# A change to a kernel

A Trainium2 kernel in Tile. Each change is traced through the code before it is run; then its result is given, and at the end why.

## The inputs

From the reference program:

~~~python
D_MODEL = 1024
BATCH = 1
SEQ = 1024
DEPTH = 1
CTX_LEN = 256
GRID_W = 64
EPS = 1e-6
HG_HEADS = 4
HG_DK = 128
HG_DV = 128
HG_KEY_WIDTH = HG_HEADS * HG_DK
HG_WIDTH = HG_HEADS * HG_DV
HG_CHUNK = 16
CM_CHUNK = 128
CM_GROUPS = 4
CM_WIDTH = 512
CM_GROUP_DIM = CM_WIDTH // CM_GROUPS
ROWS_PER_CHUNK = CM_CHUNK // GRID_W
SPLIT_IDX = (HG_KEY_WIDTH, 2 * HG_KEY_WIDTH, 3 * HG_KEY_WIDTH, 3 * HG_KEY_WIDTH + HG_WIDTH,
             3 * HG_KEY_WIDTH + 2 * HG_WIDTH, 3 * HG_KEY_WIDTH + 2 * HG_WIDTH + 2 * CM_WIDTH)
D_IN = 3 * HG_KEY_WIDTH + 2 * HG_WIDTH + 2 * CM_WIDTH + 2 * D_MODEL
N_EXPERTS = 64
TOP_K = 8
N_EXPERT_GROUPS = 8
TOPK_GROUPS = 4
D_EXPERT = 256
D_SHARED = 256
ROUTED_SCALE = 2.5
MOE_BLOCK = 256
kernel_name = 'hybrid_hgrn2_chunkmlp_moe_prefix_dit'
_drawn_inputs = setup_inputs
def setup_inputs(seed: int = 0) -> dict:
    key = jax.random.key(seed)
    ks = jax.random.split(key, 26)
    def nrm(k, shape, scale):
        return jax.random.normal(k, shape, jnp.float32) * scale
    def gain(k, shape):
        return 1.0 + nrm(k, shape, 0.05)
    D = D_MODEL
    return {
        'x': nrm(ks[0], (BATCH, SEQ, D), 1.0),
        'c': nrm(ks[1], (BATCH, D), 1.0),
        'ctx': nrm(ks[2], (BATCH, CTX_LEN, D), 1.0),
        'c_ctx': nrm(ks[3], (D,), 1.0),
        'w_ada': nrm(ks[4], (DEPTH, D, 6 * D), 0.5 * D ** -0.5),
        'b_ada': nrm(ks[5], (DEPTH, 6 * D), 0.02),
        'g_pre_mix': gain(ks[6], (DEPTH, D)),
        'g_post_mix': gain(ks[7], (DEPTH, D)),
        'g_pre_ffn': gain(ks[8], (DEPTH, D)),
        'g_post_ffn': gain(ks[9], (DEPTH, D)),
        'w_in': nrm(ks[10], (DEPTH, D, D_IN), D ** -0.5),
        'lb_logits': nrm(ks[11], (2, DEPTH + 1, HG_KEY_WIDTH), 0.1),
        'g_hgrn_out': gain(ks[12], (DEPTH, HG_DV)),
        'cm_ln_g': gain(ks[13], (DEPTH, CM_WIDTH)),
        'cm_ln_b': nrm(ks[14], (DEPTH, CM_WIDTH), 0.02),
        'w_spatial': nrm(ks[15], (DEPTH, CM_GROUPS, CM_CHUNK, CM_CHUNK), CM_CHUNK ** -0.5),
        'b_spatial': 1.0 + nrm(ks[16], (DEPTH, CM_CHUNK, CM_GROUPS), 0.1),
        'w_branch_a': nrm(ks[17], (DEPTH, HG_WIDTH, D), HG_WIDTH ** -0.5),
        'w_branch_b': nrm(ks[18], (DEPTH, CM_WIDTH, D), CM_WIDTH ** -0.5),
        'w_out': nrm(ks[19], (DEPTH, D, D), D ** -0.5),
        'w_router': nrm(ks[20], (DEPTH, D, N_EXPERTS), D ** -0.5),
        'b_router': nrm(ks[21], (DEPTH, N_EXPERTS), 0.01),
        'w_expert_gu': nrm(ks[22], (DEPTH, N_EXPERTS, D, 2 * D_EXPERT), D ** -0.5),
        'w_expert_down': nrm(ks[23], (DEPTH, N_EXPERTS, D_EXPERT, D), D_EXPERT ** -0.5),
        'w_shared_gu': nrm(ks[24], (DEPTH, D, 2 * D_SHARED), D ** -0.5),
        'w_shared_down': nrm(ks[25], (DEPTH, D_SHARED, D), D_SHARED ** -0.5),
    }
def setup_inputs(seed=0):
    import zlib
    import numpy as np
    out = dict(_drawn_inputs(seed))
    spreads = {}
    factors = {'ctx': 8.0, 'c_ctx': 8.0, 'g_post_ffn': 3.779, 'lb_logits': 6.965, 'cm_ln_b': 4.69}
    for name, (base, spread) in spreads.items():
        noise = np.random.default_rng([zlib.crc32(name.encode()), seed]).standard_normal(out[name].shape)
        drawn = base * np.exp(spread * noise) if base else spread * noise
        out[name] = jnp.asarray(drawn.astype(out[name].dtype))
    for name, factor in factors.items():
        out[name] = (out[name] * factor).astype(out[name].dtype)
    return out
~~~

## The kernel

This version passes the check below. Parts that the changes do not touch are left out, as marked.

~~~python
from contextlib import ExitStack
import concourse.bass as bass
import concourse.tile as tile
from concourse import mybir
from concourse.bass import ds
from concourse.masks import make_identity
from concourse._compat import with_exitstack
F32 = mybir.dt.float32
F32R = mybir.dt.float32r
F16 = mybir.dt.float16
BF16 = mybir.dt.bfloat16
I32 = mybir.dt.int32
AF = mybir.ActivationFunctionType
OP = mybir.AluOpType
AX = mybir.AxisListType
PSUM = bass.MemoryType.PSUM
DRAM = bass.MemoryType.DRAM
P = 128
D = 1024
T = 1024
L = 256
NH = 4
KB = D // P
EPS = 1e-6
NE = 64
STEPS = (64, 64, 64, 63, 60, 53, 46, 39, 33, 28, 19, 15, 12, 10, 7, 7, 3, 3, 3, 2, 2, 1, 1, 1)
# ... lines 27 to 38 stand in the diff
    def dump(name, ap, idx=None):
        if dbg and name in dbg:
            d = dbg[name]
            SP.dma_start(d if idx is None else d[idx], ap)
    cp = ctx.enter_context(tc.tile_pool(name="const", bufs=1))
    wp = ctx.enter_context(tc.tile_pool(name="pass", bufs=1))
    ph1 = ExitStack()
    c1 = ph1.enter_context(tc.tile_pool(name="const1", bufs=1))
    ident = cp.tile([P, P], F32, name="ident")
    make_identity(nc, ident)
    ones = cp.tile([P, P], F32, name="ones")
    V.memset(ones, 1.0)
    smask = c1.tile([P, 512], F32, name="smask")
    V.memset(smask, 1.0)
    V.memset(smask[:, 0:512:16], 0.0)
    smask8 = c1.tile([P, 32], F32, name="smask8")
    V.memset(smask8, 1.0)
    V.memset(smask8[:, 0:32:8], 0.0)
    triF = c1.tile([P, P], I32, name="triF")
    lowS = c1.tile([P, P], I32, name="lowS")
    eye32 = c1.tile([P, 32], I32, name="eye32")
# ... lines 60 to 63 left out
    st_ = wp.tile([P, 3 * P], F32, name="setup", tag="y", bufs=2)
    if True:
        G.iota(pI[:, 0:1], [[0, 1]], base=0, channel_multiplier=1)
        G.iota(colI, [[1, P]], base=0, channel_multiplier=0)
# ... lines 68 to 74 left out
        V.tensor_scalar(c16i, colI, 4, None, op0=OP.arith_shift_right)
# ... lines 76 to 78 left out
        V.tensor_tensor(ge, ge, c16, op=OP.mult)
# ... lines 80 to 82 left out
        V.tensor_scalar(eye32, colF[:, 0:32], pF[:, 2:3], None, op0=OP.is_equal)
    vt = c1.tile([P, 64], F32, name="vt")
    scl = c1.tile([P, KB, 2], F32, name="scl")
    A1 = c1.tile([P, KB, 2], F32, name="A1")
    B1 = c1.tile([P, KB, 2], F32, name="B1")
    lbp = c1.tile([P, 8], F32, name="lbp")
    lbm = c1.tile([P, 8], F32, name="lbm")
    gout = c1.tile([P, 1], F32, name="gout")
    def rsqrt(pool, ss, n, mul, nm):
        v = pool.tile([P, n], F32, name=f"rv{nm}", tag="rv", bufs=3)
        i = pool.tile([P, n], I32, name=f"ri{nm}", tag="ri", bufs=3)
        y = pool.tile([P, n], F32, name=f"ry{nm}", tag="ry", bufs=4)
        t = pool.tile([P, n], F32, name=f"rt{nm}", tag="rt", bufs=3)
        V.tensor_scalar(v, ss, mul, EPS, op0=OP.mult, op1=OP.add)
        V.tensor_scalar(i, v.bitcast(I32), 1, None, op0=OP.arith_shift_right)
        V.tensor_scalar(y.bitcast(I32), i, -1.0, float(0x5F3759DF), op0=OP.mult, op1=OP.add)
        for _ in range(3):
            V.tensor_tensor(t, y, y, op=OP.mult)
            V.scalar_tensor_tensor(t, t, -0.5, v, op0=OP.mult, op1=OP.mult)
            V.scalar_tensor_tensor(y, t, 1.5, y, op0=OP.add, op1=OP.mult)
        return y
    def split(h, l, src, heng="act"):
        if heng == "act":
            A.copy(h, src)
        else:
            V.tensor_copy(h, src)
        V.tensor_sub(l, src, h.bitcast(F32))
    def mm3(ps, terms):
        n = len(terms)
        for i, (ah, al, bh, bl) in enumerate(terms):
            TE.matmul(ps, ah, bh, start=(i == 0), stop=False)
            TE.matmul(ps, ah, bl, start=False, stop=False)
            last = TE.matmul(ps, al, bh, start=False, stop=(i == n - 1))
        return last
    pp = ph1.enter_context(tc.tile_pool(name="p1", bufs=1))
    psp = ph1.enter_context(tc.tile_pool(name="ps1", bufs=1, space=PSUM))
    NT2 = 39
    N4 = 2
    def t2(nm, shape=(P, 512), dt=F32):
        return pp.tile(list(shape), dt, name=nm, tag="t2", bufs=NT2)
    def er(nm, dt=F32):
        return wp.tile([P, 2, 512], dt, name=nm, tag="er", bufs=8)
    def pj(nm, n=512, dt=F32):
        return pp.tile([P, n], dt, name=nm, tag="pj", bufs=17)
    def sm(nm, n):
        return pp.tile([P, n], F32, name=nm, tag="sm", bufs=8)
    def pmm(nm, shape=(P, 512)):
        return psp.tile(list(shape), F32, name=nm, tag="mm", bufs=4)
    def ptr(nm, shape=(P, 512)):
# ... lines 132 to 155 stand in the diff
        for i in range(nt):
# ... lines 157 to 218 stand in the diff
            raw = pp.tile([P, 2, 512], F32, name=f"wr{nm}{kp}", tag="wr", bufs=3)
            SP.dma_start(raw, w_in[kp * 256:(kp + 1) * 256, col:col + 512].rearrange("(k p) f -> p k f", p=P))
            for j in range(2):
                h, l = al(f"w{nm}h{kp}{j}", dt=F32R), al(f"w{nm}l{kp}{j}", dt=F32R)
# ... lines 223 to 228 stand in the diff
        if si == 0:
            hs = [t[:, i] for t in (er(f"hh{sn}{k}", F32R) for k in range(KB // 2)) for i in range(2)]
            ls = [t[:, i] for t in (er(f"hl{sn}{k}", F32R) for k in range(KB // 2)) for i in range(2)]
        elif si == 1:
            hs = [t2(f"hh{sn}{k}", dt=F32R) for k in range(KB)]
            ls = [t2(f"hl{sn}{k}", dt=F32R) for k in range(KB)]
        else:
            hs2 = [t2(f"hh{sn}{k}", (P, 2, 256), F32R) for k in range(KB // 2)]
            ls2 = [t2(f"hl{sn}{k}", (P, 2, 256), F32R) for k in range(KB // 2)]
            hs = [hs2[k // 2][:, k % 2] for k in range(KB)]
# ... lines 239 to 285 stand in the diff
        h = pp.tile([P, nk, P], F32R, name=f"wh{nm}", tag="wh", bufs=2)
        l = wp.tile([P, nk, P], F32R, name=f"wl{nm}", tag="y", bufs=2)
        split(h, l, raw)
        return h, l
    def tokrows(w, si, i, nm):
        ps = pmm(f"ps{nm}")
        for k in range(KB):
            tokpart(ps, w, si, i, k)
        return ps
    def featrows(hw, si, nm):
        n = 512 if si < 2 else 256
# ... lines 297 to 317 stand in the diff
    V.tensor_tensor(lmv, lbv[:, :, 0, :], lbv[:, :, 1, :], op=OP.max)
    le = t2("le", (P, 2, 8))
    for b in range(2):
        V.tensor_tensor(le[:, b].rearrange("p (a k) -> p a k", a=2), lbv[:, :, b, :], lmv, op=OP.subtract)
    A.activation(le, le, AF.Exp)
    V.tensor_tensor(lm, le[:, 0], le[:, 1], op=OP.add)
    V.reciprocal(lm, lm)
    V.tensor_tensor(lbp, le[:, 0], lm, op=OP.mult)
    V.tensor_scalar(lbm, lbp, -1.0, 1.0, op0=OP.mult, op1=OP.add)
    def load_v(h):
        r = []
        for si in (0, 1):
            t = pp.tile([P, 4, P], F32, name=f"vh{h}{si}", tag="v", bufs=4)
            SP.dma_start(t, vsp[si * 512:si * 512 + 512, h * P:(h + 1) * P].rearrange("(b p) e -> p b e", p=P))
            r += [t[:, b] for b in range(4)]
        return r
    def proj(h):
        r = {}
        for nm, col in (("f0", C_FF), ("f1", C_FB), ("q", C_Q)):
            hw = narrow(w_in, col + h * P, f"{nm}{h}")
            for si in (0, 1):
                z = pj(f"{nm}{h}{si}")
                A.copy(z, featrows(hw, si, f"{nm}{h}{si}"))
                r[nm, si] = z
        return r
    def sigmoids(h, r):
        for si in (0, 1):
            for d in range(2):
                z = r[f"f{d}", si]
                m = pj(f"m{h}{d}{si}")
                A.activation(m, z, AF.Sigmoid, scale=-1.0)
                A.activation(z, z, AF.Sigmoid)
                r[f"f{d}", si] = (z, m)
        for si in (0, 1):
            e = t2(f"sq{h}{si}")
            last = A.activation(e, r["q", si], AF.Sigmoid)
            V.tensor_tensor(r["q", si], r["q", si], e, op=OP.mult)
        marks["sig"] = last.ins
    def bc16(ap):
        return ap
    def gates(hs, d, si, sp, sm, q):
        n = 512
        nsb, nch = n // P, n // 16
        nm = f"{hs[0]}{d}{si}"
        w = n // len(hs)
        sub = [(slice(i * w, i * w + w), slice(d * 4 + h, d * 4 + h + 1)) for i, h in enumerate(hs)]
        for cs, ix in sub:
            A.activation(sp[:, cs], sp[:, cs], AF.Ln, bias=lbp[:, ix], scale=lbm[:, ix])
# ... lines 366 to 371 left out
        last, mid = (15, 7) if d == 0 else (0, 8)
        c3 = ch(cc)
        Tl = c3[:, :, last]
        X = pp.tile([P, 4 * nch + nsb], F32, name=f"X{nm}", tag="X", bufs=8)
        In = pp.tile([P, nch], F32, name=f"In{nm}", tag="In", bufs=2)
        if d == 0:
            V.tensor_tensor_scan(In, smask8[:, 0:nch], Tl, 0.0, op0=OP.mult, op1=OP.add)
        else:
            V.tensor_tensor_scan(In[:, ::-1], smask8[:, 0:nch], c3[:, ::-1, last], 0.0, op0=OP.mult, op1=OP.add)
# ... lines 381 to 385 left out
        V.tensor_tensor(b8(FK), tot.unsqueeze(2).broadcast_to((P, nsb, 8)), In8, op=OP.subtract)
# ... lines 387 to 389 left out
        if need:
            V.tensor_tensor(FQ, In, Tl, op=OP.subtract)
            p3 = In8[:, :, 3 if d == 0 else 4].unsqueeze(2).broadcast_to((P, nsb, 4))
            kh = slice(0, 4) if d == 0 else slice(4, 8)
            qh = slice(4, 8) if d == 0 else slice(0, 4)
# ... lines 395 to 398 left out
            T4 = c3.rearrange("p (s c) j -> p s c j", c=4)[:, :, 1:3, last]
# ... lines 400 to 406 left out
        V.tensor_tensor(ch(e), bc(Tl), c3, op=OP.subtract)
        A.activation(e, e, AF.Exp)
        for cs, ix in sub:
            V.scalar_tensor_tensor(e[:, cs], sm[:, cs], lbm[:, ix], e[:, cs], op0=OP.mult, op1=OP.mult)
        ke = e
        r = dict(ke=ke, tot=Xt, FK=bc(FK), FQ=bc(FQ))
        if need:
# ... lines 414 to 416 left out
            A.activation(kd, dm, AF.Exp, scale=-1.0)
            A.activation(dm, dm, AF.Exp)
            marks["exp"] = A.activation(cc, cc, AF.Exp).ins
            V.scalar_tensor_tensor(kd, sm, lbm[:, sub[0][1]], kd, op0=OP.mult, op1=OP.mult)
# ... lines 421 to 440 left out
    def kTrans(h, d, si, g):
        nsb = 4
        pt = ptr(f"pk{h}{d}{si}")
        for s in range(nsb):
            TE.transpose(pt[:, s * P:(s + 1) * P], g["ke"][:, s * P:(s + 1) * P], ident)
        kt = t2(f"kt{h}{d}{si}", (P, nsb * P))
        A.copy(kt, pt[:, 0:nsb * P])
        return kt
    def scores(h, si, gf, gb):
        at = phg(f"at{h}{si}")
        dp = phg(f"dp{h}{si}", (P, 2, 4, 32))
        for s in range(4):
# ... lines 453 to 455 left out
            for g in (0, 64):
                a, b = o + g, o + g + 32
                TE.matmul(at[g:g + 32, b:b + 32], gf["w32"][:, a:a + 32], gf["w32"][:, b:b + 32], start=True, stop=True,
                          tile_position=(0, g))
                TE.matmul(at[g + 32:g + 64, a:a + 32], gb["w32"][:, b:b + 32], gb["w32"][:, a:a + 32], start=True,
                          stop=True, tile_position=(0, g + 32))
            for b in range(4):
                r, a = 32 * b, o + 32 * b
                TE.matmul(at[r:r + 32, a + 16:a + 32], gf["ke"][:, a:a + 32], gf["qe"][:, a + 16:a + 32], start=True,
                          stop=True, tile_position=(0, r))
                TE.matmul(at[r:r + 32, a:a + 16], gb["ke"][:, a:a + 32], gb["qe"][:, a:a + 16], start=True, stop=True,
                          tile_position=(0, r))
                TE.matmul(dp[r:r + 32, 0, s], gf["kd"][:, a:a + 32], gf["qd"][:, a:a + 32], start=True, stop=True,
                          tile_position=(0, r))
                TE.matmul(dp[r:r + 32, 1, s], gb["kd"][:, a:a + 32], gb["qd"][:, a:a + 32], start=True, stop=True,
                          tile_position=(0, r))
        at_s = t2(f"ats{h}{si}")
        A.copy(at_s, at)
        dg = t2(f"dg{h}{si}", (P, 2, 4, 32))
        G.memset(dg[:, 0], 0.0)
        e4 = eye32.unsqueeze(1).broadcast_to((P, 4, 32))
        V.copy_predicated(dg[:, 0], e4, dp[:, 1])
        V.tensor_tensor(dg[:, 0], dg[:, 0], dp[:, 0], op=OP.add)
        A.copy(dg[:, 1], dp[:, 1])
# ... lines 480 to 485 left out
    asp = dr.tile([512, T], F32, name="asp")
    def hgrn(h, pr):
        g, kt = {}, {}
        hs = slice(h * P, (h + 1) * P)
        vh = load_v(h)
        ats = []
        for si in range(2):
            for d in range(2):
                g[d, si] = gates([h], d, si, *pr[f"f{d}", si], pr["q", si])
            ats.append(scores(h, si, g[0, si], g[1, si]))
# ... lines 496 to 499 left out
        for d in range(2):
# ... lines 501 to 508 left out
            for (si, b), (so, bo) in zip(lat[:-1], lat[1:]):
                pu = ptr(f"pu{h}{d}{si}{b}", (P, P))
# ... lines 511 to 514 left out
        for si in range(2):
            po = phg(f"po{h}{si}")
            for b in range(4):
                bs = slice(b * P, (b + 1) * P)
# ... lines 519 to 521 left out
            on = t2(f"on{h}{si}")
            ss = pp.tile([P, 4], F32, name=f"hss{h}{si}", tag="hss", bufs=2)
            for b in range(4):
                bs = slice(b * P, (b + 1) * P)
                A.activation(on[:, bs], po[:, bs], AF.Square, accum_out=ss[:, b:b + 1])
            rs = rsqrt(pp, ss, 4, 1.0 / P, f"h{h}{si}")
            for b in range(4):
                bs = slice(b * P, (b + 1) * P)
                V.tensor_scalar(on[:, bs], po[:, bs], rs[:, b:b + 1], None, op0=OP.mult)
            pt = ptr(f"pa{h}{si}")
            for b in range(4):
                bs = slice(b * P, (b + 1) * P)
                TE.transpose(pt[:, bs], on[:, bs], ident)
            A.activation(on, pt, AF.Copy, scale=gout)
            marks["asp"] = SP.dma_start(asp[hs, si * 512:si * 512 + 512], on)
    s_ctx = {}
    zc = {}
    def context_proj():
        for d in range(2):
            for hp in range(2):
                z = pj(f"zc{d}{hp}")
                for j in range(2):
                    hw = narrow(w_in, (C_FF, C_FB)[d] + (hp * 2 + j) * P, f"c{d}{hp}{j}")
                    A.copy(z[:, j * 256:j * 256 + 256], featrows(hw, 2, f"c{d}{hp}{j}"))
                zc[d, hp] = z
    def context_sig():
        for k, z in zc.items():
            m = pj(f"mc{k[0]}{k[1]}")
            A.activation(m, z, AF.Sigmoid, scale=-1.0)
            A.activation(z, z, AF.Sigmoid)
            zc[k] = (z, m)
    def context():
        vc = []
        for b in range(2):
            t = t2(f"vc{b}")
            SP.dma_start(t, vsp[T + b * P:T + b * P + P, :])
            vc.append(t)
        for (d, hp), (z, m) in zc.items():
# ... lines 560 to 562 left out
            for j in range(2):
                h = hp * 2 + j
                st = pp.tile([P, P], F32, name=f"sx{h}{d}", tag="sx", bufs=8)
# ... lines 566 to 576 left out
    def spatial():
# ... lines 578 to 598 left out
        for si in range(2):
            for i in range(4):
                ps = tokrows(wv, si, i, f"cv{si}{i}")
# ... lines 602 to 607 left out
                rs = rsqrt(pp, ag[:, 1:2], 1, 1.0, f"l{si}{i}")
                V.tensor_scalar(va, va, ag[:, 0:1], rs, op0=OP.subtract, op1=OP.mult)
                vn.append(va)
        for g in range(4):
            hw = narrow(w_in, C_U + g * P, f"u{g}")
            for si in range(2):
# ... lines 614 to 620 left out
                ps = featrows(hw, si, f"u{g}{si}")
# ... lines 622 to 645 left out
        V.tensor_tensor(g_, g_, e, op=OP.mult)
        V.tensor_tensor(a, a, g_, op=OP.mult)
# ... lines 648 to 651 left out
    def branch_b():
        for j in range(KB):
            wg = narrow(w_in, C_GB + j * P, f"gb{j}")
            wb = narrow(wbb, j * P, f"bb{j}", 4)
            for si in range(2):
                ps = featrows(wg, si, f"gb{j}{si}")
# ... lines 658 to 666 left out
    def wo_part(k):
        raw = pp.tile([P, 2, 512], F32, name=f"wro{k}", tag="wr", bufs=3)
        SP.dma_start(raw, w_out[k * P:(k + 1) * P, :].rearrange("p (h f) -> p h f", h=2))
        hs = []
        for hf in range(2):
# ... lines 672 to 676 left out
    def branch_a():
        mk = marks["ysp", 7].ins
        for j in range(KB):
            wa = narrow(wba, j * P, f"ba{j}", 4)
# ... lines 681 to 701 left out
    def ada_rows(ms):
        for m in ms:
# ... lines 704 to 712 left out
            ps = ptr(f"pad{m}")
            TE.matmul(ps, ones, acc, start=True, stop=True)
            bb = pp.tile([P, 512], F32, name=f"bad{m}", tag="bb", bufs=1)
# ... lines 716 to 734 left out
    def choose(i, s_, r):
# ... lines 736 to 740 left out
        V.tensor_tensor(sel, s_, brb, op=OP.add)
        g3 = lambda a, n: a.rearrange("p (g j) -> p g j", j=n)
        s8 = g3(sel, 8)
        hi, lo = g3(cut(32), 4), g3(cut(32), 4)
# ... lines 745 to 758 left out
        V.tensor_tensor(gm, gr, gs, op=OP.not_equal)
# ... lines 760 to 768 left out
        V.tensor_scalar(s_, s_, wsum, 2.5, op0=OP.mult, op1=OP.mult)
# ... lines 770 to 772 left out
        si, b = i // 4, i % 4
        bs = slice(b * P, (b + 1) * P)
        ps = [pmm(f"po{i}{hf}") for hf in range(2)]
        for hf in range(2):
            mm3(ps[hf], [(yT[k, si][0][:, bs], yT[k, si][1][:, bs]) + wo[k][hf] for k in range(KB)])
        s2 = pp.tile([P, 2], F32, name=f"ys{i}", tag="ys", bufs=2)
        sq = pp.tile([P, 512], F32, name=f"ysq{i}", tag="go", bufs=2)
        for hf in range(2):
            A.activation(sq, ps[hf], AF.Square, accum_out=s2[:, hf:hf + 1])
        V.tensor_tensor(s2[:, 0:1], s2[:, 0:1], s2[:, 1:2], op=OP.add)
        rs = rsqrt(pp, s2[:, 0:1], 1, 1.0 / D, f"y{i}")
        x1 = al(i)
        for hf in range(2):
# ... lines 786 to 795 left out
        for hf in range(2):
            A.activation(sq, x1[hf], AF.Square, accum_out=s3[:, hf:hf + 1])
        V.tensor_tensor(s3[:, 0:1], s3[:, 0:1], s3[:, 1:2], op=OP.add)
        rs = rsqrt(pool, s3[:, 0:1], 1, 1.0 / D, f"z{i}")
        for hf in range(2):
# ... lines 801 to 806 left out
        for hf in range(2):
# ... lines 808 to 820 left out
                    r = pp.tile([P, D], F32, name=f"arow{i}", tag="wr", bufs=3)
# ... lines 822 to 848 left out
        for dst, steps, f, unit in ((capc, STEPS, OP.is_lt, 16.0), (basc, TSTEPS, OP.min, 128.0)):
# ... lines 850 to 875 left out
    ep = ex.enter_context(tc.tile_pool(name="ex", bufs=1, reuse_waits="tile"))
    eps = ex.enter_context(tc.tile_pool(name="eps", bufs=1, space=PSUM, reuse_waits="tile"))
# ... lines 878 to 897 left out
    class Weights:
        def __init__(self, gu, down, nm):
            self.gu, self.down, self.nm = gu, down, nm
            self.raw, self.g, self.d, self.nload = [], [], {}, 0
        def load(self, n=6, q=SP):
            for kp in range(self.nload, min(self.nload + n, 6)):
                raw = wp.tile([P, 2, 512], F32, name=f"er{self.nm}{kp}", tag="er", bufs=8)
                if kp < 4:
                    last = q.dma_start(raw, self.gu(kp * 256, 256).rearrange("o (k p) f -> p (o k) f", p=P))
                else:
                    last = q.dma_start(raw, self.down((kp - 4) * P, P).rearrange("o p (h f) -> p (o h) f", h=2))
# ... lines 909 to 911 left out
        def split(self, n=6):
            for _ in range(min(n, len(self.raw))):
                kp, raw = self.raw.pop(0)
                h = ep.tile([P, 2, 512], F32R, name=f"eh{self.nm}{kp}", tag="eh", bufs=12)
                l = ep.tile([P, 2, 512], F32R, name=f"el{self.nm}{kp}", tag="el", bufs=12)
                split(h, l, raw)
                for j in range(2):
                    if kp < 4:
                        self.g.append((h[:, j], l[:, j]))
                    else:
                        self.d[kp - 4, j] = (h[:, j], l[:, j])
# ... lines 923 to 925 left out
    def rows_in(gx, R, off, x2, nm):
        n = 4 if R > 64 else 8
        for k0 in range(0, KB, n):
            pt = epst(f"px{nm}{k0}")
            for k in range(n):
                TE.transpose(pt[:, k * R:(k + 1) * R], gx[0:R, (k0 + k) * P:(k0 + k + 1) * P], ident[0:R, 0:R])
            ks = slice(k0, k0 + n)
# ... lines 933 to 950 left out
    def unit_in(gs_, rows, slot, nm):
# ... lines 952 to 955 left out
        def tile_in(j):
            gx, R, wt = gs_[j], rows[j][1], wts[j]
            rows_in(gx, R, j * P, x2, f"{nm}{j}")
            if wt is not None:
                wj = ep.tile([P, NE], F32, name=f"wj{nm}{j}", tag="wj", bufs=2)
                sl = slot if isinstance(slot, float) else slot[0:R]
                V.scalar_tensor_tensor(wj[0:R], rank[0:R], sl, gx[0:R, D:HX], op0=OP.is_equal, op1=OP.mult,
                                       accum_out=wt[0:R])
        tile_in(0)
        return C, x2, wts, (lambda: tile_in(1)) if len(rows) > 1 else None
    def unit_up(u, wg, nm, mid=None):
# ... lines 967 to 981 left out
        for b in range(4):
            fs = slice(b * P, (b + 1) * P)
# ... lines 984 to 998 left out
    def unit_act(u, a, nm):
        C = u[0]
        if C <= P:
            pt = epst(f"pt{nm}")
# ... lines 1003 to 1031 left out
    for s in order:
        first = sum(ntile[:s])
        rows = [(idx[:, first + j:first + j + 1], min(P, ncap[s] - j * P)) for j in range(ntile[s])]
        if P < ncap[s] < 2 * P:
            units.append((s, rows, float(s), f"{s}_"))
        else:
            units += [(s, [r], float(s), f"{s}_{j}") for j, r in enumerate(rows)]
    sw_ = Weights(lambda r, n: w_shared_gu[0:1, r:r + n, :], lambda r, n: w_shared_down[0:1, r:r + n, :], "s")
    G.dma_start(sx0, h2x[0:P, 0:D])
    sw_.load(q=G)
    scr = ep.tile([P, NSCR], F32, name="scr")
    gxs += [ep.tile([P, HX], F32, name=f"gx{i}") for i in range(NG)]
    for t in gxs:
        G.memset(t, 0.0)
    weights = {"s": sw_}
    seq = ["s"] + order
    def reserve(s):
        with tc.issue_after(marks[f"{seq[max(seq.index(s) - 2, 0)]}"]):
            reg = SP.value_load(eid[0:1, s:s + 1], min_val=0, max_val=NE - 1)
        weights[s] = dyn_expert(reg, f"{s}")
    def advance(s, n):
# ... lines 1053 to 1055 left out
        w.split(n)
# ... lines 1057 to 1065 left out
    def step(n):
# ... lines 1067 to 1071 left out
        if n < len(units):
            s, rows, slot, nm = units[n]
            us[n] = unit_in(fetched.pop(n), rows, slot, nm)
        advance(nx, 2)
        def mid(m=n - 2):
            if m >= 0:
                ta[m] = unit_act(us[m], pa.pop(m), units[m][3])
# ... lines 1079 to 1081 left out
        if 0 <= n - 1 < len(units):
            s, _, _, nm = units[n - 1]
            pa[n - 1] = unit_up(us[n - 1], weights[s].g, nm, mid)
        elif n >= 2:
            mid()
        if n >= 2:
            s, rows, _, nm = units[n - 2]
            unit_down(rows, ta.pop(n - 2), weights[s].d, us.pop(n - 2)[2], nm)
        advance(nx, 2)
    views, used = {}, [0]
    def rtile(nm, shape, dt=F32, tag=None):
# ... lines 1093 to 1114 left out
    ch6 = ep.tile([P, 512], F32, name="ch6", tag="el", bufs=12)
    r7 = ep.tile([P, 2, 512], F32, name="r7", tag="eh", bufs=12)
    wr7 = r7[:, 0].rearrange("p (k e) -> p k e", k=KB)
    G.dma_start(wr7, w_router[0].rearrange("(k p) e -> p k e", p=P))
    f7 = ep.tile([P, 2, 512], F32, name="f7", tag="el", bufs=12)
    step(0)
    sw_.split()
    step(1)
    step(2)
    out_h2(7, x1_7, ep, f7[:, 0])
# ... lines 1125 to 1129 left out
    V.tensor_scalar(tid, tid, 1.0, None, op0=OP.add)
    coi = rtile("coi", (P, NTT), I32)
    cof = rtile("cof", (P, NTT), F16)
    G.iota(coi, [[1, NTT]], base=0, channel_multiplier=0)
    A.copy(cof, coi)
# ... lines 1135 to 1142 left out
    TE.matmul(pos, ust, mbf, start=True, stop=False)
# ... lines 1144 to 1158 left out
    V.tensor_scalar(rd, ident[0:NE, 0:NE], rc, None, op0=OP.mult)
# ... lines 1160 to 1167 left out
    TE.matmul(pei, ebc, psl, start=True, stop=True)
# ... lines 1169 to 1174 left out
    TE.matmul(pcap, capb, psl, start=True, stop=True)
    TE.matmul(pbas, basb, psl, start=True, stop=True)
    bas, cap = rtile("bas", (P, NE)), rtile("cap", (P, NE))
    V.tensor_copy(cap, pcap)
    A.copy(bas, pbas)
    ov, ovi, nb, ob = rtile("ov", (P, NE)), rtile("ovi", (P, NE), I32), rtile("nb", (P, NE)), rtile("ob", (P, NE))
    V.tensor_tensor(ov, cnt, cap, op=OP.subtract)
    V.tensor_scalar(ovi, ov, 0.0, 127.0, op0=OP.max, op1=OP.add)
    V.tensor_scalar(ovi, ovi, 7, None, op0=OP.arith_shift_right)
    V.tensor_copy(nb, ovi)
    V.tensor_tensor_scan(ob, one_r, nb, 0.0, op0=OP.mult, op1=OP.add)
    V.tensor_copy(novi[:, 0:1], ob[:, NE - 1:NE])
    V.tensor_tensor(ob, ob, nb, op=OP.subtract)
    jmp = rtile("jmp", (P, NE))
    V.tensor_scalar(jmp, ob, 128.0, float(NT_STATIC * 128), op0=OP.mult, op1=OP.add)
    V.tensor_tensor(jmp, jmp, cap, op=OP.subtract)
    V.tensor_tensor(jmp, jmp, bas, op=OP.subtract)
    bt = lambda a: a.unsqueeze(1).broadcast_to((P, KB, NE))
    V.tensor_tensor(dst, pos, bt(cap), op=OP.is_ge)
    V.tensor_tensor(dst, dst, bt(jmp), op=OP.mult)
    V.tensor_tensor(dst, dst, bt(bas), op=OP.add)
    V.scalar_tensor_tensor(dst, pos, 1.0, dst, op0=OP.add, op1=OP.add)
    V.tensor_tensor(dst, dst, mbf, op=OP.mult)
# ... lines 1198 to 1203 left out
    V.tensor_scalar(d2, di, 7, None, op0=OP.arith_shift_right)
    V.tensor_copy(da, d2)
    V.tensor_scalar(d2, di, 127, None, op0=OP.bitwise_and)
# ... lines 1207 to 1209 left out
    def tokens(js):
        with tc.issue_after(marks["down"].ins):
# ... lines 1212 to 1215 left out
    for i in range(KB):
        oa = ep.tile([P, 8, NTT], F16, name=f"oa{i}", tag="eh", bufs=12)
        ob_ = ep.tile([P, 8, P], F16, name=f"ob{i}", tag="el", bufs=12)
        for k in range(8):
            j = slice(i * 8 + k, i * 8 + k + 1)
            V.tensor_scalar(oa[:, k], cof, da[:, j], tid[:, i:i + 1], op0=OP.is_equal, op1=OP.mult)
            V.tensor_scalar(ob_[:, k], cof[:, 0:P], db[:, j], None, op0=OP.is_equal)
        hot.append((oa, ob_))
        if i % 2:
            step(3 + i // 2)
            tokens({5: range(4), 7: range(4, 6)}.get(i, ()))
# ... lines 1227 to 1229 left out
    V.tensor_scalar(dmy, pF[:, 0:1], float(T + 1), None, op0=OP.add)
    emp = rtile("emp", (P, NTT), tag="coi")
    V.tensor_scalar(emp, pix, 0.0, dmy, op0=OP.is_equal, op1=OP.mult)
# ... lines 1233 to 1243 left out
    V.tensor_tensor(jg, jg, jl, op=OP.mult)
    poe = pos[:, 0, 0:NOV]
    TE.matmul(poe, ebc, jg, start=True, stop=True)
# ... lines 1247 to 1250 left out
    TE.matmul(pos_, rbc, jg, start=True, stop=True)
    V.tensor_copy(ovs, pos_)
    dump("idx", idx)
    dump("eid", eid)
    dump("novi", novi)
    gxs += [scr[:, i * HX:(i + 1) * HX] for i in range(2)]
    for t in gxs[NG:]:
        G.memset(t, 0.0)
    for n in range(8, len(units) + 2):
        step(n)
    x1s = [ep.tile([P, D], F32, name=f"fx{i}", tag="eh" if i < 4 else "el", bufs=12) for i in range(8)]
    g2 = wp.tile([P, D], F32, name="g2", tag="y", bufs=2)
    for i in range(8):
        SP.dma_start(x1s[i], x1d[i * P:(i + 1) * P])
    arow_load(g2, 3)
    nov = nc.values_load(novi[0:1, 0:1], min_val=0, max_val=NOV)
    with tc.For_i(0, nov, 1) as it:
        reg = SP.value_load(ove[0:1, ds(it, 1)], min_val=0, max_val=NE - 1)
        w = dyn_expert(reg, "o")
        w.load()
        w.split()
        ic = ep.tile([P, 1], I32, name="ic")
        V.tensor_copy(ic, idx[:, ds(it + NT_STATIC, 1)])
        so = ep.tile([P, 1], F32, name="so")
        V.tensor_copy(so, ovs[:, ds(it, 1)])
        rows = [(ic, P)]
        u = unit_in(unit_fetch(rows, so), rows, so, "o")
        unit_down(rows, unit_act(u, unit_up(u, w.g, "o"), "o"), w.d, u[2], "o")
    fs = [ep.tile([P, D], F32, name=f"f{i}", tag="eh" if i < 4 else "el", bufs=12) for i in range(8)]
    fsq = ep.tile([P, KB], F32, name="fsq")
# ... lines 1281 to 1296 stand in the diff
        "w_out", "w_router", "b_router", "w_expert_gu", "w_expert_down", "w_shared_gu", "w_shared_down"]
def kernel(**inputs):
    import numpy as _np
    import concourse.bacc as _bacc
    from concourse.bass_utils import run_bass_kernel_spmd as _run
    nc = _bacc.Bacc("TRN2", target_bir_lowering=False, num_devices=1)
    arrays, args = {}, []
    for name in _INS:
        a = _np.ascontiguousarray(inputs[name])
        arrays[f"in_{name}_dram"] = a
        args.append(nc.dram_tensor(f"in_{name}_dram", a.shape, mybir.dt.from_np(a.dtype), kind="ExternalInput").ap())
    args.append(nc.dram_tensor("out_0_dram", (1, T, D), F32, kind="ExternalOutput").ap())
    with tile.TileContext(nc) as tc:
        layer(tc, *args)
    r = _run(nc, [arrays], core_ids=[0])
    return r.results[0]["out_0_dram"]
~~~

## The check

Each version is built for the chip and then run in the instruction-level simulator with its race detector on. The run must end, and the outputs must be finite and agree with the reference within bounds. A version can fail by a data race, a semaphore race, a deadlock, NaN or inf, wrong values, a read of memory that it has not written, or a refusal by the build. The simulator fills memory that was never written with NaN and refuses most reads of bytes that still belong to an earlier tile. Tile gives a tile its slot at its first write; tiles of one tag take their slots in the order in which the code first writes them, while other ready work may be reordered; a deadlock over slots is found when the kernel is built.

## Change 1, to the kernel above

~~~diff
--- before.py
+++ after.py
@@ -27,12 +27,29 @@
 TSTEPS = STEPS[::8]
 NT_STATIC = sum(TSTEPS)
 C_Q, C_FF, C_FB, C_I, C_G, C_U, C_V, C_GA, C_GB = 0, 512, 1024, 1536, 2048, 2560, 3072, 3584, 4608
+class InOrder:
+    def __init__(self, tc, eng):
+        self.tc, self.eng, self.on, self.last = tc, eng, False, None
+    def __getattr__(self, name):
+        f = getattr(self.eng, name)
+        if not self.on:
+            return f
+        def call(*a, **k):
+            with self.tc.issue_after(self.last) if self.last is not None else ExitStack():
+                i = f(*a, **k)
+            self.last = i.ins
+            return i
+        return call
 @with_exitstack
 def layer(ctx: ExitStack, tc, x, c, cx, c_ctx, w_ada, b_ada, g_pre_mix, g_post_mix, g_pre_ffn, g_post_ffn, w_in,
           lb_logits, g_hgrn_out, cm_ln_g, cm_ln_b, w_spatial, b_spatial, w_branch_a, w_branch_b,
           w_out, w_router, b_router, w_expert_gu, w_expert_down, w_shared_gu, w_shared_down, out, dbg=None):
     nc = tc.nc
-    V, A, G, TE, SP = nc.vector, nc.scalar, nc.gpsimd, nc.tensor, nc.sync
+    G = nc.gpsimd
+    V, A, TE, SP = (InOrder(tc, e) for e in (nc.vector, nc.scalar, nc.tensor, nc.sync))
+    def in_order(on, *engines):
+        for e in engines:
+            e.on, e.last = on, None
     x, cx = x[0], cx[0]
     w_ada, w_in, w_out = w_ada[0], w_in[0], w_out[0]
     wba, wbb = w_branch_a[0], w_branch_b[0]
@@ -132,24 +149,9 @@
         return psp.tile(list(shape), F32, name=nm, tag="tr", bufs=2)
     def phg(nm, shape=(P, 512)):
         return psp.tile(list(shape), F32, name=nm, tag="hg", bufs=2)
-    crow = t2("crow", (16, P))
-    SP.dma_start(crow[0:8], c.rearrange("o (k p) -> (o k) p", p=P))
-    A.dma_start(crow[8:16], c_ctx.rearrange("(k p) -> k p", p=P))
-    vrow = t2("vrow", (48, P))
-    A.dma_start(vrow[0:8], g_pre_mix.rearrange("o (k p) -> (o k) p", p=P))
-    A.dma_start(vrow[8:24], b_ada[:, 0:2048].rearrange("o (k p) -> (o k) p", p=P))
-    A.dma_start(vrow[24:40], lb_logits.rearrange("a b (k p) -> (a b k) p", p=P))
-    A.dma_start(vrow[40:44], cm_ln_g.rearrange("o (k p) -> (o k) p", p=P))
-    A.dma_start(vrow[44:48], cm_ln_b.rearrange("o (k p) -> (o k) p", p=P))
-    A.dma_start(gout, g_hgrn_out.rearrange("o p -> p o"))
-    pc = ptr("pc", (P, 16))
-    TE.transpose(pc, crow, ident[0:16, 0:16])
-    sg_ = t2("sg_", (P, 16))
-    A.activation(sg_, pc, AF.Sigmoid)
-    V.tensor_tensor(scl.rearrange("p k s -> p s k"), pc.rearrange("p (s k) -> p s k", s=2),
-                    sg_.rearrange("p (s k) -> p s k", s=2), op=OP.mult)
     marks = {}
     SEG = [("a", x, 0, 4, 0), ("b", x, 512, 4, 0), ("c", cx, 0, 2, 1)]
+    in_order(True, V, A, TE, SP)
     def seg_load(si, q, al):
         sn, src, r0, nt, s = SEG[si]
         xt = [al(f"x{sn}{i}") for i in range(nt)]
@@ -157,62 +159,52 @@
             for hf in range(2):
                 (q or (A, SP)[hf]).dma_start(xt[i][hf], src[r0 + i * P:r0 + (i + 1) * P, hf * 512:(hf + 1) * 512])
         return xt
+    sums = {}
+    def seg_squares(si, xt, i):
+        sn = SEG[si][0]
+        if i == 0:
+            sums[si] = sm(f"ss{sn}", 4)
+        sq = t2(f"sq{sn}{i}")
+        s2 = sm(f"s2{sn}{i}", 2)
+        for hf in range(2):
+            A.activation(sq, xt[i][hf], AF.Square, accum_out=s2[:, hf:hf + 1])
+        V.tensor_tensor(sums[si][:, i:i + 1], s2[:, 0:1], s2[:, 1:2], op=OP.add)
     def seg_norm(si, xt):
         sn, src, r0, nt, s = SEG[si]
-        ss = sm(f"ss{sn}", 4)
-        for i in range(nt):
-            sq = t2(f"sq{sn}{i}")
-            s2 = sm(f"s2{sn}{i}", 2)
-            for hf in range(2):
-                A.activation(sq, xt[i][hf], AF.Square, accum_out=s2[:, hf:hf + 1])
-            V.tensor_tensor(ss[:, i:i + 1], s2[:, 0:1], s2[:, 1:2], op=OP.add)
-        rs = rsqrt(pp, ss[:, 0:nt], nt, 1.0 / D, f"x{sn}")
+        rs = rsqrt(pp, sums[si][:, 0:nt], nt, 1.0 / D, f"x{sn}")
         for i in range(nt):
             for hf in range(2):
-                marks["norm"] = V.tensor_scalar(xt[i][hf], xt[i][hf], rs[:, i:i + 1], None, op0=OP.mult)
+                V.tensor_scalar(xt[i][hf], xt[i][hf], rs[:, i:i + 1], None, op0=OP.mult)
+            yield
     def two(tag, bufs):
         def al(nm):
             t = (wp if tag == "y" else pp).tile([P, 2, 512], F32, name=nm, tag=tag, bufs=bufs)
             return [t[:, 0], t[:, 1]]
         return al
+    crow = t2("crow", (16, P))
+    SP.dma_start(crow[0:8], c.rearrange("o (k p) -> (o k) p", p=P))
+    A.dma_start(crow[8:16], c_ctx.rearrange("(k p) -> k p", p=P))
     xt0 = seg_load(0, None, lambda nm: [t2(nm + "l"), t2(nm + "h")])
-    seg_norm(0, xt0)
-    scl32 = c1.tile([P, KB, 32], F32, name="scl32")
-    V.memset(scl32, 0.0)
-    V.tensor_copy(scl32[:, :, 0:2], scl)
-    sel2 = c1.tile([P, 2], F32, name="sel2")
-    V.tensor_copy(sel2, eye32[:, 0:2])
-    def ada_first(m, fill=iter(())):
-        ps = phg(f"pad_{m}")
-        for k0 in (0, 4):
-            was = [(t2 if m == 1 else pj)(f"wa{m}{k}") for k in range(k0, k0 + 4)]
-            for g in range(4):
-                last = SP.dma_start(was[g], w_ada[(k0 + g) * P:(k0 + g + 1) * P, m * 512:(m + 1) * 512])
-            for _ in range(4):
-                next(fill, None)
-            mm = None
-            for g in (3, 0, 1, 2):
-                with tc.issue_after(mm.ins) if mm else ExitStack():
-                    i = TE.matmul(ps[32 * g:32 * g + 32], scl32[:, k0 + g], was[g], start=(k0 == 0), stop=(k0 == 4),
-                                  tile_position=(0, 32 * g))
-                mm = mm or i
-        mrow = t2(f"mrow{m}")
-        V.tensor_copy(mrow, ps)
-        pada = ptr(f"pada{m}", (P, 4, 2))
-        for j in range(4):
-            TE.matmul(pada[:, j], mrow[:, j * P:(j + 1) * P], sel2, start=True, stop=True)
-        n = m * 4
-        for s in range(2):
-            if m < 2:
-                V.tensor_tensor(B1[:, n:n + 4, s], pada[:, :, s], vt[:, 24 + n:28 + n], op=OP.add)
-            else:
-                V.tensor_tensor(A1[:, n - 8:n - 4, s], pada[:, :, s], vt[:, 24 + n:28 + n], op=OP.add)
-                V.tensor_tensor(A1[:, n - 8:n - 4, s], A1[:, n - 8:n - 4, s], vt[:, 8 + n:12 + n], op=OP.mult)
-        return last.ins
-    pv = ptr("pv", (P, 48))
-    TE.transpose(pv, vrow, ident[0:48, 0:48])
-    V.tensor_copy(vt[:, 16:64], pv)
-    V.tensor_scalar(vt[:, 32:40], vt[:, 32:40], 1.0, None, op0=OP.add)
+    vrow = t2("vrow", (48, P))
+    vecs = [(vrow[0:8], g_pre_mix.rearrange("o (k p) -> (o k) p", p=P)),
+            (vrow[8:24], b_ada[:, 0:2048].rearrange("o (k p) -> (o k) p", p=P)),
+            (vrow[24:40], lb_logits.rearrange("a b (k p) -> (a b k) p", p=P)),
+            (vrow[40:44], cm_ln_g.rearrange("o (k p) -> (o k) p", p=P)),
+            (vrow[44:48], cm_ln_b.rearrange("o (k p) -> (o k) p", p=P)),
+            (gout, g_hgrn_out.rearrange("o p -> p o"))]
+    wat = {}
+    def ada_load(m):
+        for k in range(KB):
+            wat[m, k] = (t2 if m == 1 else pj)(f"wa{m}{k}")
+            SP.dma_start(wat[m, k], w_ada[k * P:(k + 1) * P, m * 512:(m + 1) * 512])
+            if m == 0 and k in (1, 2, 3, 5, 6, 7):
+                SP.dma_start(*vecs.pop(0))
+    raws = {}
+    def wide_load(kps):
+        for kp in kps:
+            raws[kp] = pp.tile([P, 2, 512], F32, name=f"wri{kp}", tag="wr", bufs=3)
+            SP.dma_start(raws[kp], w_in[kp * 256:(kp + 1) * 256, C_I:C_I + 512].rearrange("(k p) f -> p k f", p=P))
+    wi = []
     def wide(col, nm, al, kps=range(4)):
         r = []
         for kp in kps:
@@ -223,6 +215,45 @@
                 split(h, l, raw[:, j])
                 r.append((h, l))
         return r
+    def wide_split(kp):
+        for j in range(2):
+            h, l = pj(f"wih{kp}{j}", dt=F32R), pj(f"wil{kp}{j}", dt=F32R)
+            split(h, l, raws[kp][:, j])
+            wi.append((h, l))
+    pc = ptr("pc", (P, 16))
+    TE.transpose(pc, crow, ident[0:16, 0:16])
+    sg_ = t2("sg_", (P, 16))
+    A.activation(sg_, pc, AF.Sigmoid)
+    V.tensor_tensor(scl.rearrange("p k s -> p s k"), pc.rearrange("p (s k) -> p s k", s=2),
+                    sg_.rearrange("p (s k) -> p s k", s=2), op=OP.mult)
+    scl32 = c1.tile([P, KB, 32], F32, name="scl32")
+    V.memset(scl32, 0.0)
+    V.tensor_copy(scl32[:, :, 0:2], scl)
+    sel2 = c1.tile([P, 2], F32, name="sel2")
+    V.tensor_copy(sel2, eye32[:, 0:2])
+    pads, mrows, padas = {}, {}, {}
+    def ada_mm(m, k0):
+        if k0 == 0:
+            pads[m] = phg(f"pad_{m}")
+        for g in (3, 0, 1, 2):
+            TE.matmul(pads[m][32 * g:32 * g + 32], scl32[:, k0 + g], wat[m, k0 + g], start=(k0 == 0), stop=(k0 == 4),
+                      tile_position=(0, 32 * g))
+    def ada_row(m):
+        mrows[m] = t2(f"mrow{m}")
+        V.tensor_copy(mrows[m], pads[m])
+    def ada_col(m):
+        pada = phg(f"pada{m}", (P, 4, 2))
+        for j in range(4):
+            TE.matmul(pada[:, j], mrows[m][:, j * P:(j + 1) * P], sel2, start=True, stop=True)
+        n = m * 4
+        if m < 2:
+            for s in range(2):
+                V.tensor_tensor(B1[:, n:n + 4, s], pada[:, :, s], vt[:, 24 + n:28 + n], op=OP.add)
+        else:
+            for s in range(2):
+                V.tensor_tensor(A1[:, n - 8:n - 4, s], pada[:, :, s], vt[:, 24 + n:28 + n], op=OP.add)
+            for s in range(2):
+                V.tensor_tensor(A1[:, n - 8:n - 4, s], A1[:, n - 8:n - 4, s], vt[:, 8 + n:12 + n], op=OP.mult)
     hh, hl = [], []
     def seg_mod_tiles(si):
         sn = SEG[si][0]
@@ -239,47 +270,124 @@
             ls = [ls2[k // 2][:, k % 2] for k in range(KB)]
         hh.append(hs)
         hl.append(ls)
-    def seg_mod(si, xt, ks=range(KB)):
+    pts = {}
+    def turn(si, xt, k):
+        sn, src, r0, nt, s = SEG[si]
+        pts[si, k] = ptr(f"pt{sn}{k}")
+        for i in range(nt):
+            TE.transpose(pts[si, k][:, i * P:(i + 1) * P], xt[i][k // 4][:, (k % 4) * P:(k % 4 + 1) * P], ident)
+    def modulate(si, k):
         sn, src, r0, nt, s = SEG[si]
         n = nt * P
-        if ks[0] == 0:
+        if k == 0:
             seg_mod_tiles(si)
-        hs, ls = hh[si], hl[si]
-        for k in ks:
-            pt = ptr(f"pt{sn}{k}")
-            for i in range(nt):
-                TE.transpose(pt[:, i * P:(i + 1) * P], xt[i][k // 4][:, (k % 4) * P:(k % 4 + 1) * P], ident)
-            f = t2(f"f{sn}{k}")
-            A.activation(f[:, 0:n], pt[:, 0:n], AF.Identity, bias=B1[:, k, s:s + 1], scale=A1[:, k, s:s + 1])
-            V.tensor_copy(hs[k], f[:, 0:n])
-            V.tensor_sub(ls[k], f[:, 0:n], hs[k].bitcast(F32))
-            dump("hT", f[:, 0:n], (slice(k * P, (k + 1) * P), slice([0, 512, 1024][si], [0, 512, 1024][si] + n)))
+        f = t2(f"f{sn}{k}")
+        A.activation(f[:, 0:n], pts[si, k][:, 0:n], AF.Identity, bias=B1[:, k, s:s + 1], scale=A1[:, k, s:s + 1])
+        V.tensor_copy(hh[si][k], f[:, 0:n])
+        V.tensor_sub(hl[si][k], f[:, 0:n], hh[si][k].bitcast(F32))
+        dump("hT", f[:, 0:n], (slice(k * P, (k + 1) * P), slice([0, 512, 1024][si], [0, 512, 1024][si] + n)))
     def tokpart(ps, w, si, i, k):
         ah, al = (t[si][k][:, i * P:(i + 1) * P] for t in (hh, hl))
         for a, b in ((ah, w[k][0]), (ah, w[k][1]), (al, w[k][0])):
             TE.matmul(ps, a, b, start=(k == 0 and a is ah and b is w[k][0]), stop=(k == KB - 1 and a is al))
-    wi, vps = [], [pmm(f"psv0{i}") for i in range(4)]
-    def first_values(ks):
-        for k in ks:
-            for i in range(4):
-                yield tokpart(vps[i], wi, 0, i, k)
-    for h in range(2):
-        fill = first_values(range(4)) if h else iter(())
-        for m in (h, h + 2):
-            mk = ada_first(m, fill)
-        with tc.issue_after(mk):
-            wi += wide(C_I, "i", pj, range(2 * h, 2 * h + 2))
-        if h:
-            tags = iter(("wh", "y") * 2)
-            with tc.issue_after(mk):
-                xt1 = seg_load(1, SP, lambda nm: two(next(tags), 2)(nm))
-                xt2 = seg_load(2, SP, lambda nm: [pp.tile([P, 512], F32, name=f"{nm}{hf}", tag="v", bufs=4) for hf in range(2)])
-            seg_norm(1, xt1)
-        seg_mod(0, xt0, range(4 * h, 4 * h + 4))
-    for _ in fill:
+    dr = ctx.enter_context(tc.tile_pool(name="dram", bufs=1, space=DRAM))
+    vsp = dr.tile([T + L, 512], F32, name="vsp")
+    vps = {}
+    def vals(si, k, tiles):
+        for i in tiles:
+            if k == 0:
+                vps[si, i] = pmm(f"psv{si}{i}")
+            tokpart(vps[si, i], wi, si, i, k)
+    def vals_out(si, i):
+        t = t2(f"v{si}{i}")
+        A.copy(t, vps[si, i])
+        r0 = SEG[si][2] + i * P + (T if si == 2 else 0)
+        SP.dma_start(vsp[r0:r0 + P, :], t)
+    ada_load(0)
+    ada_load(2)
+    wide_load((0, 1))
+    for i in range(4):
+        seg_squares(0, xt0, i)
+    ada_mm(0, 0)
+    ada_mm(0, 4)
+    norm = seg_norm(0, xt0)
+    next(norm)
+    next(norm)
+    ada_row(0)
+    for _ in norm:
         pass
-    for _ in first_values(range(4, 8)):
-        pass
+    pv = ptr("pv", (P, 48))
+    TE.transpose(pv, vrow, ident[0:48, 0:48])
+    V.tensor_copy(vt[:, 16:64], pv)
+    last = V.tensor_scalar(vt[:, 32:40], vt[:, 32:40], 1.0, None, op0=OP.add)
+    marks["norm"] = last
+    ada_mm(2, 0)
+    ada_col(0)
+    ada_mm(2, 4)
+    ada_row(2)
+    ada_load(1)
+    ada_load(3)
+    wide_load((2, 3))
+    tags = iter(("wh", "y") * 2)
+    xt1 = seg_load(1, SP, lambda nm: two(next(tags), 2)(nm))
+    xt2 = seg_load(2, SP, lambda nm: [pp.tile([P, 512], F32, name=f"{nm}{hf}", tag="v", bufs=4) for hf in range(2)])
+    in_order(False, SP)
+    turn(0, xt0, 0)
+    turn(0, xt0, 1)
+    wide_split(0)
+    ada_col(2)
+    modulate(0, 0)
+    modulate(0, 1)
+    vals(0, 0, range(4))
+    turn(0, xt0, 2)
+    wide_split(1)
+    modulate(0, 2)
+    ada_mm(1, 0)
+    vals(0, 1, range(4))
+    turn(0, xt0, 3)
+    modulate(0, 3)
+    ada_mm(1, 4)
+    ada_row(1)
+    vals(0, 2, range(4))
+    ada_mm(3, 0)
+    ada_col(1)
+    ada_mm(3, 4)
+    ada_row(3)
+    wide_split(2)
+    vals(0, 3, range(2))
+    ada_col(3)
+    turn(0, xt0, 4)
+    modulate(0, 4)
+    turn(0, xt0, 5)
+    vals(0, 3, range(2, 4))
+    modulate(0, 5)
+    wide_split(3)
+    seg_squares(1, xt1, 0)
+    steps = [(si, k) for si in range(3) for k in range(KB)]
+    xts = (xt0, xt1, xt2)
+    side = {(0, 4): lambda: seg_squares(1, xt1, 1),
+            (0, 5): lambda: (seg_squares(1, xt1, 2), seg_squares(1, xt1, 3), [None for _ in seg_norm(1, xt1)]),
+            (1, 0): lambda: seg_squares(2, xt2, 0), (1, 1): lambda: seg_squares(2, xt2, 1),
+            (1, 2): lambda: [None for _ in seg_norm(2, xt2)]}
+    for n in range(4, len(steps)):
+        si, k = steps[n]
+        nt = SEG[si][3]
+        ahead = steps[n + 2] if n + 2 < len(steps) else None
+        if k < KB - 2:
+            turn(ahead[0], xts[ahead[0]], ahead[1])
+            modulate(*ahead)
+            side.get((si, k), lambda: None)()
+            vals(si, k, range(nt))
+        elif k == KB - 2:
+            for i in range(nt):
+                vals(si, k, (i,))
+                vals(si, k + 1, (i,))
+                if ahead and i < 2:
+                    a = steps[n + 2 + i]
+                    turn(a[0], xts[a[0]], a[1])
+                    modulate(*a)
+                vals_out(si, i)
+    in_order(False, V, A, TE)
     def narrow(w, col, nm, nk=KB):
         raw = pp.tile([P, nk, P], F32, name=f"wr{nm}", tag="wr", bufs=3)
         SP.dma_start(raw, w[:, col:col + P].rearrange("(k p) f -> p k f", p=P))
@@ -297,21 +405,6 @@
         ps = pmm(f"ps{nm}")
         mm3(ps[:, 0:n], [(hw[0][:, k], hw[1][:, k], hh[si][k], hl[si][k]) for k in range(KB)])
         return ps[:, 0:n]
-    dr = ctx.enter_context(tc.tile_pool(name="dram", bufs=1, space=DRAM))
-    vsp = dr.tile([T + L, 512], F32, name="vsp")
-    def values(si):
-        for i in range(SEG[si][3]):
-            ps = tokrows(wi, si, i, f"v{si}{i}") if si else vps[i]
-            t = t2(f"v{si}{i}")
-            A.copy(t, ps)
-            r0 = SEG[si][2] + i * P + (T if si == 2 else 0)
-            SP.dma_start(vsp[r0:r0 + P, :], t)
-    values(0)
-    seg_norm(2, xt2)
-    seg_mod(1, xt1)
-    values(1)
-    seg_mod(2, xt2)
-    values(2)
     lbv = vt[:, 40:56].rearrange("p (a b k) -> p a b k", a=2, b=2)
     lm = t2("lm", (P, 8))
     lmv = lm.rearrange("p (a k) -> p a k", a=2)
@@ -1281,16 +1374,17 @@
     for i in range(8):
         SP.dma_start(fs[i], acc[i * P:(i + 1) * P])
         dump("f", fs[i], slice(i * P, (i + 1) * P))
-    for j, (lo, hi) in enumerate(((0, 3), (3, 8))):
+    for lo, hi in ((0, 4), (4, 8)):
         for i in range(lo, hi):
             sq = wp.tile([P, D], F32, name=f"fq{i}", tag="er", bufs=8)
             A.activation(sq, fs[i], AF.Square, accum_out=fsq[:, i:i + 1])
-        rs = rsqrt(ep, fsq[:, lo:hi], hi - lo, 1.0 / D, f"f{j}")
+            fg = wp.tile([P, D], F32, name=f"fg{i}", tag="er", bufs=8)
+            V.tensor_tensor(fg, fs[i], g2, op=OP.mult)
+            fs[i] = fg
+        rs = rsqrt(ep, fsq[:, lo:hi], hi - lo, 1.0 / D, f"f{lo}")
         for i in range(lo, hi):
-            f = fs[i]
-            V.scalar_tensor_tensor(f, f, rs[:, i - lo:i - lo + 1], g2, op0=OP.mult, op1=OP.mult)
-            (G if i % 2 == 0 and i < 7 else V).tensor_tensor(f, f, x1s[i], op=OP.add)
-            SP.dma_start(out[0, i * P:(i + 1) * P], f)
+            V.scalar_tensor_tensor(x1s[i], fs[i], rs[:, i - lo:i - lo + 1], x1s[i], op0=OP.mult, op1=OP.add)
+            SP.dma_start(out[0, i * P:(i + 1) * P], x1s[i])
     ex.close()
 _INS = ["x", "c", "ctx", "c_ctx", "w_ada", "b_ada", "g_pre_mix", "g_post_mix", "g_pre_ffn", "g_post_ffn", "w_in",
         "lb_logits", "g_hgrn_out", "cm_ln_g", "cm_ln_b", "w_spatial", "b_spatial", "w_branch_a", "w_branch_b",
~~~

### Trace

1. Hunks in order.
- Hunk 1: `InOrder` wraps V, A, TE, SP; while on, each instruction is queued behind the previous one of its engine.
- Hunk 2: the `crow`/`vrow` setup is moved; `in_order(True, V, A, TE, SP)` is added.
- Hunk 3: `seg_squares`, generator `seg_norm`, `ada_load` (tags `pj`, `t2`), `wide_load` (tag `wr`, bufs 3).
- Hunk 4: `wide_split` (tag `pj`), `ada_mm`, `ada_row`, `ada_col`; `pada` moves from `ptr` to `phg` (tag `hg`, bufs 2).
- Hunk 5: `turn`, `modulate`, `vals`, `vals_out` and a hand-written schedule (tags `tr`, `mm`, `t2`, `er`, `wh`, `y`, `v`).
- Hunk 6: `values` and the old calls are removed.
- Hunk 7: the tail gains `fg` tiles in tag `er` (bufs 8), and the result goes into `x1s[i]`.

2. Tag `pj`, 17 slots, first writes in code order. `ada_load(0)` takes 8 and `ada_load(2)` takes 8, making 16. `ada_load(1)` uses `t2`. `ada_load(3)` makes tiles 17 to 24. `wide_split(0)` makes 25 to 28, `wide_split(1)` 29 to 32, `wide_split(2)` 33 to 36, `wide_split(3)` 37 to 40. Can a tile wait on a release that follows it in a queue?
- Tiles 18 to 24 need 7 releases; `ada_mm(0, 0)` and `ada_mm(0, 4)` free 8 and depend only on earlier loads and `scl32`.
- Tiles 25 to 33 need 16 releases in all; `ada_mm(2, 0)` and `ada_mm(2, 4)` give them, and both precede `turn(0, xt0, 0)` on TE.
- Tiles 34 to 40 need up to 23 releases, so the wa3 tiles. `ada_mm(3, 0)` and `ada_mm(3, 4)` stand before `wide_split(2)` in the code, giving 24.
Peak wi use is 16 of 17. No cycle on `pj`.

3. Tag `wr`, 3 slots, with SP in order. `raws[0]`, `raws[1]`, `raws[2]` fill it. `raws[3]` waits for `wide_split(0)` to finish with `raws[0]`. Behind it on SP are the xt1 and xt2 loads only; `ada_load(1)` and `ada_load(3)` come before it. Does `wide_split(0)` need anything behind `raws[3]`? Its A copies follow the squares of xt0, and its V subtractions follow `ada_row(2)`. Its `pj` slots come from step 2. None depends on xt1, so the blocked SP queue drains.

4. Tag `hg`, 2 banks. Order of first writes: pad0, pad2 (`ada_mm(2, 0)`), pada0, pada2, pad1, pad3, pada1, pada3.
- pada0 needs pad0 free: `ada_row(0)` precedes it.
- pada2 needs pad2 (`ada_row(2)`) or pada0 free; both are done.
- pad1 and pad3 take the banks of pad2 and pada2, whose V reads precede `modulate(0, 0)`.
- pada1 follows `ada_row(1)`, pada3 follows `ada_row(3)`.
Accumulation: `ada_mm` uses `start=(k0 == 0)` per 32-partition quadrant. The Trainium skill, "PSUM — Partial Sum Buffer", states that the first-matmul flag clears written-bits only in the bank and quadrants written, and that groups in different quadrants are independent. `ada_col(0)` runs between `ada_mm(2, 0)` and `ada_mm(2, 4)` but in the other live tile's bank. The four `pada[:, j]` matmuls share a bank but each has `start=True, stop=True`, so nothing accumulates.

5. Who writes `vt`, `A1`, `B1` before the reads? `vecs` has 6 entries, popped at k = 1, 2, 3, 5, 6, 7 of `ada_load(0)`, before `TE.transpose(pv, vrow, ...)`. `vt[:, 16:64]` and the +1 on `vt[:, 32:40]` precede `ada_col(0)`. For m = 2, n = 8: `vt[:, 32:36]` and `vt[:, 16:20]`, writing `A1[:, 0:4]`. `ada_col(0)` and `ada_col(2)` precede `modulate(0, 0)`; `ada_col(1)` and `ada_col(3)` write columns 4 to 7 before `modulate(0, 4)`. All reads are covered.

6. Tag `tr`, 2 banks. pc, pv, then `turn` 0 and 1 fill both banks; `ada_col(2)` sits in `hg`, so it does not wait on them. `turn(0, xt0, 2)` waits for the A read in `modulate(0, 0)`, earlier in code. From then on each `turn` is followed by its `modulate`. No cycle.

7. The main loop by hand.
- n = 4, (0,4): ahead (0,6). n = 5: ahead (0,7), then squares 2 and 3 and `seg_norm(1, xt1)`.
- n = 6, k = 6: i = 0 turns steps[8] = (1,0), i = 1 turns steps[9] = (1,1); xt1 is already normalised.
- n = 7, k = 7: neither branch runs.
- n = 8, (1,0): ahead (1,2). n = 10: `seg_norm(2, xt2)`, before n = 14 turns (2,0) and (2,1).
- n = 22, (2,6): n + 2 = 24, `ahead` is None; tiles 0 and 1 finish and are stored.
Every k from 0 to 7 is modulated before `vals` reads it. `wi` holds 2 entries after `wide_split(0)`, 4 before `vals(0, 2)`, 6 before `vals(0, 3)` and 8 before k = 4. Tag `mm` has 4 banks: segment 1's `psv1i` are first written at n = 8, after all four `vals_out(0, i)` copies. `tokpart` opens at k = 0 and each tile has its own bank.

8. Tag `t2`, 39 slots. Early: crow, 8 xt0, vrow, `sg_`, 4 `sq`, mrows and 8 wa1, about 25. At n = 6, xt0 and wa1 are released and segment 1 takes 16. At n = 14 segment 2 takes 8 more, 24 plus short-lived `f` and `v`. Under 39. Tag `sm` (8): each `s2` is freed by the next V add.

9. The tail, tag `er`, 8 slots of 4 KiB. First group: `fq0, fg0, ... fq3, fg3` are 8 tiles. Each `fq` has one accessor and is released after its activation. The `fg` tiles live until the `scalar_tensor_tensor` of their own group, which needs `fsq[:, 0:4]` only. At most 4 `fg` plus one `fq` must be live, and the second group's tiles come later in write order. `hh[0]` and `hl[0]` in `er` belong to the first phase. No new space: [P, D] fp32 equals [P, 2, 512]. Values: `(fs*g2)*rs + x1s` equals the old result; `rsqrt` widths become 4 and 4. `fs[i] = fg` rebinds after the square of the original is traced. All operands are SBUF on V from partition 0.

10. Removed blocks. The old `issue_after(mk)` edges only ordered queues; Tile still derives data waits. `marks["norm"]` remains an instruction object with `.ins`. Its later use is in lines left out. `wide` and `tokrows` stay defined. The wrapper reads `i.ins` for `dma_start`, `matmul`, `activation` and `tensor_scalar`, as the passing code does on those results; `dump` issues nothing with `dbg=None`, and `SP.value_load` runs with the wrapper off. While on, the forced order equals code order, so a cycle needs a slot whose release stands later in code and behind the waiter. Besides `raws[3]`, the xt1 tiles in `y` need `st_`'s slot, whose readers are setup code above. SP is freed before `vals_out`.

11. Weighing. No uncovered read, index fault or bank clash was found, and every slot chain closes. The riskiest new access is the load of `raws[3]` on the ordered SP queue, waiting for a `wr` slot; `split(h, l, raws[kp][:, j])` in `wide_split(0)` closes it without needing anything queued behind that load. The remaining risk is a slot deadlock found at build under the forced order. The forecast is a pass.

Verdict before the run: it passes the check (chance of passing: 77 in 100).

### Result

The version passed the check.

## Why change 1 passed

A near version deadlocked:

~~~text
DeadlockException: Deadlock detected!
Tile bad1_6126 (needed by I-6127, InstDMACopy from kernel.py::809) is waiting for a slot of tag 'bb' of pool 'p1' (bufs=1); all of that tag's slots are held by bad0_5985.
Tile pada2_340 (needed by I-341, InstMatmult from kernel.py::39) is waiting for a slot of tag 'tr' of pool 'ps1' (bufs=2); all of that tag's slots are held by pta0_322, pta1_327.
Tile wrc000_1067 (needed by I-1068, InstDMACopy from kernel.py::393) is waiting for a slot of tag 'wr' of pool 'p1' (bufs=3); all of that tag's slots are held by wri1_186, wri2_298, wri3_300.
If the tiles on a line above must be live at the same time, raise bufs= for their tag or give some of them another tag.
[cut]
~~~

From that version to this one:

~~~diff
--- before.py
+++ after.py
@@ -243,5 +243,5 @@
         V.tensor_copy(mrows[m], pads[m])
     def ada_col(m):
-        pada = ptr(f"pada{m}", (P, 4, 2))
+        pada = phg(f"pada{m}", (P, 4, 2))
         for j in range(4):
             TE.matmul(pada[:, j], mrows[m][:, j * P:(j + 1) * P], sel2, start=True, stop=True)
~~~

The tightest place is the PSUM tile that `ada_col` allocates while TensorE is held in code order by `InOrder`. The schedule runs `turn(0, xt0, 0)` and `turn(0, xt0, 1)`, then `ada_col(2)`, then `modulate(0, 0)`. The two turns fill both slots of tag `tr` (bufs=2), and their only readers are the activations in `modulate`, which take `scale=A1[:, k, s:s + 1]`. Columns 0 to 3 of `A1` are written by `ada_col(2)` from `pada`.

With `pada = ptr(...)`, `pada2` needs a `tr` slot that is freed only after `pada2` has been read. The message names this: `pada2_340` waits for tag 'tr', held by `pta0_322` and `pta1_327`. The `bb` and `wr` lines are likely later work stalled behind that cycle. It was found at build, so no program reached a chip.

The line `pada = phg(f"pada{m}", (P, 4, 2))` moves the tile to tag `hg`, whose holders `pad_2` and `pada0` are released by `ada_row(2)` and the V adds of `ada_col(0)`, neither waiting on `modulate`. The kernel before the change also used `ptr` there, but called `ada_first` for `h` and `h + 2` before `seg_mod`, so no such transpose was live.

The rule comes from the code and the message: a slot's release must not depend on the tile waiting for it. No run on a chip is shown.

The trace in hindsight. Step 6 decided it: both turns fill `tr`, and `ada_col(2)` "sits in `hg`"; step 4 showed those slots come free. Step 11 ranked the `raws[3]` load as riskiest; the near run puts the tight place at `pada2`.

Step 5 holds: `n = m * 4` gives 8 for m = 2, so the slices are `vt[:, 32:36]` and `vt[:, 16:20]`. Step 8's "about 25" is a fair sum of the tiles it lists: 25 with the two mrows written before `ada_load(1)`, 27 with all four, not all live together. Step 8 is false in having segment 1 take 16 slots at n = 6 and segment 2 take 8 at n = 14. A tile gets its slot at its first write, so segment 1's `hh` and `hl` tiles take 4 slots at n = 6 and reach 16 at n = 13, and segment 2's take 2 at n = 14; the error is on the safe side. Step 10 overstates the wait in `y`: the tag has two slots, so only the second xt1 tile there can wait for the slot of `st_`. Step 8's peak was an estimate, and step 10 rested on left-out lines for `marks["norm"]` and the `st_` readers. The pass settles those doubts and the build-time deadlock.

To carry over. When a schedule is re-interleaved by hand, list at each new tile of a small-`bufs` PSUM tag which tiles hold the slots, and check that at least one slot is free or held by a tile whose remaining writers and readers neither need a value computed through the waiting tile nor stand, on an engine held in code order, behind an instruction that uses it.
